# A change to a kernel

A Trainium2 kernel in Tile for eight cores. Each change is traced through the code before it is run; then its result is given, and at the end why.

## The inputs

From the reference program:

~~~python
D_MODEL = 1024
BATCH = 1
SEQ = 1024
DEPTH = 4
N_MIXERS = 3
BLOCK_Q = 128
EPS = 1e-6
GLA_HEADS = 4
GLA_KEY_DIM = D_MODEL // 2
GLA_VAL_DIM = D_MODEL
GLA_DK = GLA_KEY_DIM // GLA_HEADS
GLA_DV = GLA_VAL_DIM // GLA_HEADS
GLA_GATE_RANK = 16
GLA_GATE_NORMALIZER = 16.0
GLA_CHUNK = 64
GLA_IN = 2 * GLA_KEY_DIM + 2 * GLA_VAL_DIM + GLA_GATE_RANK
MLA_HEADS = 16
MLA_Q_RANK = 256
MLA_KV_RANK = 128
MLA_NOPE = 128
MLA_ROPE = 64
MLA_V = 128
MLA_WIDTH = MLA_HEADS * MLA_V
MLA_IN = MLA_Q_RANK + MLA_KV_RANK + MLA_ROPE + MLA_WIDTH
ROPE_THETA = 10000.0
SB_HEADS = 16
SB_HEAD_DIM = 64
SB_WIDTH = SB_HEADS * SB_HEAD_DIM
SB_IN = 4 * SB_WIDTH
N_GLA_LAYERS = (DEPTH + 2) // 3
N_MLA_LAYERS = (DEPTH + 1) // 3
N_SB_LAYERS = DEPTH // 3
kernel_name = "interleaved_gla_mla_stickbreaking_trunk"
_drawn_inputs = setup_float32
def setup_float32(seed: int = 0) -> dict:
    key = jax.random.key(0)
    ks = jax.random.split(key, 20)
    def w(k, shape, fan_in):
        return jax.random.normal(k, shape, jnp.float32) * (fan_in ** -0.5)
    def gain(k, shape):
        return 1.0 + 0.01 * jax.random.normal(k, shape, jnp.float32)
    nA, nB, nC = N_GLA_LAYERS, N_MLA_LAYERS, N_SB_LAYERS
    return {
        "x": jax.random.normal(ks[0], (BATCH, SEQ, D_MODEL), jnp.float32),
        "norm_g": gain(ks[1], (DEPTH, D_MODEL)),
        "final_g": gain(ks[2], (D_MODEL,)),
        "gla_w_in": w(ks[3], (nA, D_MODEL, GLA_IN), D_MODEL),
        "gla_w_gate2": w(ks[4], (nA, GLA_GATE_RANK, GLA_KEY_DIM), GLA_GATE_RANK),
        "gla_b_gate": 0.1 * jax.random.normal(ks[5], (nA, GLA_KEY_DIM), jnp.float32),
        "gla_norm_g": gain(ks[6], (nA, GLA_DV)),
        "gla_w_out": w(ks[7], (nA, GLA_VAL_DIM, D_MODEL), GLA_VAL_DIM),
        "mla_w_in": w(ks[8], (nB, D_MODEL, MLA_IN), D_MODEL),
        "mla_q_norm_g": gain(ks[9], (nB, MLA_Q_RANK)),
        "mla_kv_norm_g": gain(ks[10], (nB, MLA_KV_RANK)),
        "mla_w_uq": w(ks[11], (nB, MLA_Q_RANK, MLA_HEADS * (MLA_NOPE + MLA_ROPE)), MLA_Q_RANK),
        "mla_w_ukv": w(ks[12], (nB, MLA_KV_RANK, MLA_HEADS * (MLA_NOPE + MLA_V)), MLA_KV_RANK),
        "mla_w_out": w(ks[13], (nB, MLA_WIDTH, D_MODEL), MLA_WIDTH),
        "sb_w_in": w(ks[14], (nC, D_MODEL, SB_IN), D_MODEL),
        "sb_w_out": w(ks[15], (nC, SB_WIDTH, D_MODEL), SB_WIDTH),
    }
def setup_float32(seed=0):
    import zlib
    import numpy as np
    out = dict(_drawn_inputs(seed))
    spreads = {}
    factors = {'norm_g': 2.99,
     'final_g': 5.568,
     'gla_norm_g': 6.571,
     'mla_q_norm_g': 8.0,
     'mla_kv_norm_g': 8.0}
    for name, (base, spread) in spreads.items():
        noise = np.random.default_rng([zlib.crc32(name.encode()), seed]).standard_normal(out[name].shape)
        drawn = base * np.exp(spread * noise) if base else spread * noise
        out[name] = __import__('jax').numpy.asarray(drawn.astype(out[name].dtype))
    for name, factor in factors.items():
        out[name] = (out[name] * factor).astype(out[name].dtype)
    return out
def setup_inputs():
    return {k: jnp.asarray(v).astype(jnp.bfloat16) for k, v in setup_float32(0).items()}
~~~

## The kernel

This version passes the check below. Parts that the changes do not touch are left out, as marked.

~~~python
import contextlib
import numpy as np
import ml_dtypes
import concourse.bass as bass
from concourse import mybir
from concourse.libnrt import PhysicalAddress, get_dma_mask_from_physical
from concourse.replica_groups import logical_to_physical_core_id
DT = mybir.dt.bfloat16
H = mybir.dt.float16
F32 = mybir.dt.float32
AF = mybir.ActivationFunctionType
ALU = mybir.AluOpType
AX = mybir.AxisListType
G8 = [list(range(8))]
MESH = ("core_a", "core_b", "hbm")
# ... lines 16 to 53 stand in the diff
    return {
        "x": (None, MESH, None),
        "mla_w_uq": (None, None, MESH),
        "mla_w_ukv": (None, None, MESH),
    }
def _bf(a):
    return np.ascontiguousarray(a).astype(ml_dtypes.bfloat16)
def _consts():
    i = np.arange(128)
    s, t = i[:, None], i[None, :]
    ident = np.eye(128)
# ... lines 65 to 72 left out
    sb_neg = np.where(t <= s, NEG, 0.0)
    ntri = np.where(s >= t, -1.0, 0.0)
    nones = -np.ones((128, 128))
    mend = -(s > t).astype(np.float64) / 16.0
    packed = np.concatenate([ident, 0.5 * ident, m1, cm, mla_neg, sb_neg, ntri, nones, mend, m2], axis=1)
# ... lines 78 to 84 left out
    tab_t = 192.0 ** -0.5 * np.concatenate([np.tile(c64.T, (2, 1)), np.tile(s64.T, (2, 1))], axis=1)
    id16 = np.concatenate([ident, 0.5 * ident, 512.0 * ident, 8.0 * ident], axis=1)
    return _bf(packed), tab_tok.astype(np.float16), tab_t.astype(np.float16), id16.astype(np.float16)
class K:
    pass
# ... lines 90 to 99 left out
def _build(tc, nc, ins, out, wp, ap, kp):
# ... lines 101 to 106 left out
    cur = K()
    @contextlib.contextmanager
    def banks(n1, n2, ns=0):
        with tc.psum_pool(name="ps", bufs=1, reuse_waits="tile") as pp:
            cur.pp, cur.n1, cur.n2, cur.ns = pp, n1, n2, ns
            yield
    def b1(shape, dt=F32):
        return cur.pp.tile(shape, dt, name="b1", tag="b1", bufs=cur.n1)
    def bs(shape, dt=F32):
        return cur.pp.tile(shape, dt, name="bs", tag="bs", bufs=cur.ns)
    def b2(shape, dt=F32):
        return cur.pp.tile(shape, dt, name="b2", tag="b2", bufs=cur.n2)
# ... lines 119 to 122 left out
    def preload(func):
        nc.scalar.activation(dumo[:], dummy[:], func)
    preload(AF.Softplus)
# ... lines 126 to 129 left out
    ident, _, m1, cm, mla_neg, sb_neg, ntri, nones, mend = (cst[:, 128 * i:128 * i + 128] for i in range(9))
    m2 = cst[:, 1152:1160]
    ident16, hident, xident, oident = (cst16[:, 128 * i:128 * i + 128] for i in range(4))
# ... lines 133 to 163 left out
    def s2(i, shape, dt=DT):
        return kp.tile(shape, dt, name=f"s2_{i}", tag=f"s2_{i}", bufs=1)
# ... lines 166 to 169 left out
    def load_gla(j, w):
        win = ins["gla_w_in"][j].rearrange("(k p) n -> p k n", p=128)
        w.a = wp.tile([128, 8, 16], DT, name="gla_a", tag="gla_a")
        small = nc.sync
        small.dma_start(out=w.a[:], in_=win[:, :, 3072:3088])
        w.g2 = wp.tile([17, 512], DT, name="gla_g2", tag="gla_g2")
        small.dma_start(out=w.g2[0:16], in_=ins["gla_w_gate2"][j])
        small.dma_start(out=w.g2[16:17], in_=ins["gla_b_gate"][j:j + 1, :])
        w.gn = wp.tile([128, 256], DT, name="gla_gn", tag="gla_gn")
        w.part = [None] * 4
        for i, lo, n in ((1, 512, 512), (2, 1024, 1024), (0, 0, 512), (3, 2048, 1024)):
            t = wp.tile([128, 8, n], DT, name=f"gla_w{i}", tag=f"gla_w{i}")
            st = 1024 // n
            for k in range(0, 8, st):
                wload(out=t[:, k:k + st], in_=win[:, k:k + st, lo:lo + n])
            w.part[i] = t
            if i == 2 and j == 0:
                wload(out=cst[:, 0:1024], in_=d_pack[:, 0:1024])
            if i == 3:
                nc.sync.dma_start(out=w.gn[:], in_=ins["gla_norm_g"][j:j + 1, :].to_broadcast([128, 256]))
# ... lines 190 to 242 left out
    def load_sb_qkv(w):
# ... lines 244 to 252 left out
        for i in range(2):
            w.v.append(wp.tile([128, 8, 512], DT, name=f"sb_v{i}", tag=f"gla_w{i}"))
# ... lines 255 to 264 left out
    wg0 = K()
    load_gla(0, wg0)
# ... lines 267 to 270 left out
    ws = K()
# ... lines 272 to 274 left out
    def rstd_of(ssq, n, width, eps=EPS):
        ms = kp.tile([128, n], F32, name="ms", tag="ms", bufs=4)
        nc.vector.tensor_scalar(ms[:], ssq, 1.0 / width, eps, op0=ALU.mult, op1=ALU.add)
# ... lines 278 to 280 left out
    def warm(n):
        p = b1([128, 512])
        for i in range(n):
            nc.tensor.matmul(p[:], ident16, cst16[:], start=i == 0, stop=i == n - 1)
    class Norm:
        def __init__(self, gb, slot=None):
            self.gb = gb
            self.ssq = kp.tile([128, 3], F32, name="ssq", tag="ssq")
            self.xg = kp.tile([128, 1024], H, name="xg", tag="xg", bufs=1)
            self.junk = kp.tile([128, 512], DT, name="junk", tag="junk", bufs=1)
            self.part = kp.tile([128, 1], F32, name="part", tag="part")
            if slot is not None:
                self.raw = s2(slot, [128, 8, 128], H)
        def piece(self, i, add, gain=None):
            o, n = SPL[i]
            sl = slice(o, o + n)
            if gain is None:
                gain = self.gb[:, sl]
            if add is not None:
                nc.vector.tensor_tensor(out=x[:, sl], in0=x[:, sl], in1=add, op=ALU.add)
# ... lines 301 to 303 left out
            nc.scalar.activation(self.junk[:, 0:n], src, AF.Square, scale=1.0 / 512, accum_out=self.ssq[:, i:i + 1])
            nc.vector.scalar_tensor_tensor(out=self.xg[:, sl], in0=src, scalar=0.0625, in1=gain,
                                           op0=ALU.mult, op1=ALU.mult)
            if i == 2:
                nc.vector.scalar_tensor_tensor(out=self.part[:], in0=self.ssq[:, 0:1], scalar=EPS / 256,
                                               in1=self.ssq[:, 1:2], op0=ALU.add, op1=ALU.add)
        def tr(self, i):
            o, n = SPL[i]
            c, m = o // 128, n // 128
            pt = b1([128, m, 128], H)
            for k in range(m):
                nc.tensor.transpose(pt[:, k], self.xg[:, 128 * (c + k):128 * (c + k) + 128], ident16)
            if i == 0:
                nc.scalar.copy(self.raw[:, c:c + m], pt[:])
            else:
                nc.vector.tensor_copy(self.raw[:, c:c + m], pt[:])
        def pieces(self, adds, gains=(None,) * 3):
            self.piece(0, adds[0], gains[0])
            self.piece(1, adds[1], gains[1])
            if self.raw is not None:
                self.tr(0)
            self.piece(2, adds[2], gains[2])
            if self.raw is not None:
# ... lines 327 to 329 left out
        def rstd(self):
            self.ms = kp.tile([128, 1], F32, name="ms", tag="ms", bufs=4)
            nc.vector.tensor_tensor(out=self.ms[:], in0=self.ssq[:, 2:3], in1=self.part[:], op=ALU.add)
            self.r = kp.tile([128, 1], F32, name="nrstd", tag="nrstd")
            nc.gpsimd.tensor_tensor(out=self.r[:], in0=self.ms[:], in1=nhalf[:, 0:1], op=ALU.pow)
        def last(self):
            self.tr(2)
            self.dg = kp.tile([128, 128], H, name="ndg", tag="dg", bufs=4)
            nc.vector.tensor_scalar(self.dg[:], ident16, self.r[:], None, op0=ALU.mult)
        def rows(self):
            p = b1([128, 128])
# ... lines 341 to 350 stand in the diff
    def transpose_to(dst, src, n):
        for c in range(0, n, 4):
            m = min(4, n - c)
            pt = b1([128, m, 128], H)
            for i in range(m):
                nc.tensor.transpose(pt[:, i], src[:, 128 * (c + i):128 * (c + i) + 128], ident16)
            if c % 8 == 0:
                nc.vector.tensor_copy(dst[:, c:c + m], pt[:])
            else:
                nc.scalar.copy(dst[:, c:c + m], pt[:])
    def out_proj(lhs, w, groups, gb, slot):
        po = [b1([128, 512]) for _ in range(3)]
        last = groups[-1][-1]
        first = groups[0][0]
        nm = Norm(gb, slot)
        for ks in groups:
            for i, (o, n) in enumerate(SPL):
                for k in ks:
                    nc.tensor.matmul(po[i][:, 0:n], lhs(k), w(k)[:, o:o + n], start=k == first, stop=k == last)
        nm.pieces([po[i][:, 0:n] for i, (o, n) in enumerate(SPL)])
        return nm
    def gla(nm, w, gb, early, slot, hook):
# ... lines 373 to 380 left out
        coll = tc.collective(replica_groups=G8, shared_outs=[rcv[:], sin[:]], sems=2)
        cc = coll.__enter__()
        raw = nm.raw
        pk = b1([128, 512])
        def kmm(ks):
            for k in ks:
                nc.tensor.matmul(pk[:], raw[:, k], w.part[1][:, k], start=k == 0, stop=k == 7)
        nm.last()
        kmm(range(8))
        pa = b1([16, 128])
# ... lines 391 to 397 stand in the diff
        def vmm(o, n, ks):
            if o not in pv:
                pv[o] = b1([128, n])
            for k in ks:
                nc.tensor.matmul(pv[o][:], raw[:, k], w.part[2][:, k, o:o + n], start=k == 0, stop=k == 7)
            if ks[-1] == 7:
                nc.scalar.activation(v[:, o:o + n], pv[o][:], AF.Copy, scale=nm.r[:])
        vmm(0, 512, range(0, 3))
        pz = b1([128, 512])
        nc.tensor.matmul(pz[:], alT[:], w.g2[:], start=True, stop=True)
        sp = s2(10, [128, 512], H)
        nc.scalar.activation(sp[:], pz[:], AF.Softplus, scale=-1.0)
        vmm(0, 512, range(3, 7))
# ... lines 411 to 416 left out
        nc.scalar.activation(ed[:], pd[:], AF.Exp)
        eaux = kp.tile([128, 4, 8], F32, name="eaux", tag="eaux", bufs=1)
        nc.scalar.activation(eaux[:], paux[:], AF.Exp)
        kdec = s2(11, [128, 512], H)
        nc.vector.scalar_tensor_tensor(out=kdec[:], in0=pk[:], scalar=nm.r[:], in1=ed[:], op0=ALU.mult, op1=ALU.mult)
        vmm(0, 512, range(7, 8))
# ... lines 423 to 427 left out
        vmm(512, 256, range(8))
        vmm(768, 256, range(8))
# ... lines 430 to 445 left out
        n = cc.remote_dma_broadcast_einops(rcv[:], snd[:], remote_sem=cc.sems[0], rearrange="R p S c -> S p R c")
        cc.wait_inc(cc.sems[0], n, acquire=[rcv[:]])
        nc.vector.tensor_scalar(cq[:], pc[:], 42.0, -42.0, op0=ALU.min, op1=ALU.max)
        nc.scalar.activation(em[:], cq[:], AF.Exp, scale=-1.0)
        nc.scalar.activation(ep[:], cq[:], AF.Exp)
        pkT, pqT = b1([128, 4, 128]), b1([128, 4, 128])
        for i, p in ((1, pkT), (0, pqT)):
            for h in range(4):
                for k in range(8):
                    nc.tensor.matmul(p[:, h], w.part[i][:, k, 128 * h:128 * h + 128], hT[:, k],
                                     start=k == 0, stop=k == 7)
        kf = s2(16, [128, 4, 128], F32)
        nc.vector.tensor_tensor(out=kf[:], in0=pkT[:], in1=em[:], op=ALU.mult)
# ... lines 459 to 463 left out
        nc.gpsimd.tensor_tensor(out=kx[:, 0], in0=kf[:, :, 0:64],
                                in1=eaux[:, :, 4:5].to_broadcast([128, 4, 64]), op=ALU.mult)
        nc.gpsimd.tensor_tensor(out=klo[:, 0], in0=kf[:], in1=khi[:, 0], op=ALU.subtract)
        nc.vector.tensor_copy(snd2[:, 1], rcvb[:, 0, 0:128])
        for r in range(2, 8):
            for e in range(2):
                sl = slice(64 * e, 64 * e + 64)
                nc.vector.scalar_tensor_tensor(out=snd2[:, r, sl], in0=snd2[:, r - 1, sl],
                                               scalar=rcv[:, r - 1, 64:65], in1=rcvb[:, r - 1, sl],
                                               op0=ALU.mult, op1=ALU.add)
        n = cc.remote_dma_broadcast_einops(sin[:], snd2[:], remote_sem=cc.sems[1], rearrange="R p S c -> S p R c")
        cc.wait_inc(cc.sems[1], n, acquire=[sin[:]])
# ... lines 476 to 486 left out
        sgT = s2(4, [128, 8, 128], H)
        pgs = {}
        gates = []
        def gate(m0, n):
            for m in range(m0, m0 + n):
# ... lines 492 to 497 left out
                if m - c == 3:
                    th = s2(5, [128, 4, 128], H) if c == 0 else s2(11, [128, 4, 128], H)
# ... lines 500 to 508 left out
        def gate_ends():
            while gates:
                c, th, p = gates.pop(0)
# ... lines 512 to 539 left out
        ogT = kp.tile([128, 8, 128], H, name="ogT", tag="hT")
# ... lines 541 to 553 left out
        rs.append(rstd_of(gssq[:, 0:2], 2, 256.0))
        squares(1)
        og_of(0)
        rs.append(rstd_of(gssq[:, 2:4], 2, 256.0))
# ... lines 558 to 562 left out
        if early == 4:
            warm(3)
        pts = [b1([128, 4, 128]) for _ in range(2)]
        for k in range(8):
            nc.tensor.matmul(pts[k // 4][:, k % 4], og[:, 128 * k:128 * k + 128], dgs[k // 2][:], start=True, stop=True)
        for b in range(2):
            nc.vector.tensor_tensor(out=ogT[:, 4 * b:4 * b + 4], in0=pts[b][:], in1=sgT[:, 4 * b:4 * b + 4], op=ALU.mult)
        warm(4)
        return out_proj(lambda k: ogT[:, k], lambda k: w.out[:, k], [list(range(8))], gb, slot)
    def gate_T(hT, wgt, c, dst):
        pg = b1([128, 4, 128])
        for i in range(4):
            for k in range(8):
                nc.tensor.matmul(pg[:, i], wgt[:, k, 128 * (c + i):128 * (c + i) + 128], hT[:, k],
                                 start=k == 0, stop=k == 7)
        th = s2(11 + (c // 4) % 2, [128, 4, 128], H)
        nc.scalar.activation(th[:], pg[:], AF.Tanh, scale=0.5)
        def end():
            nc.vector.scalar_tensor_tensor(out=dst, in0=th[:], scalar=1.0, in1=pg[:], op0=ALU.add, op1=ALU.mult)
        return end
    def mla(nm, w):
        latT = wp.tile([128, 4, 8, 128], H, name="latT", tag="gla_w1")
        coll = tc.collective(replica_groups=G8, shared_outs=[latT[:]], sems=2)
        cc = coll.__enter__()
# ... lines 587 to 589 left out
        def lmm(p, o, ks):
            for k in ks:
                nc.tensor.matmul(p[:], nm.raw[:, k], w.lat[:, k, o:o + 256], start=k == 0, stop=k == 7)
        nm.last()
# ... lines 594 to 596 left out
        nc.vector.tensor_scalar(epx[:], nm.ms[:], EPS, None, op0=ALU.mult)
# ... lines 598 to 601 left out
        sgT = [s2(15 + i, [128, 8, 128], H) for i in range(2)]
        def lat_T(a):
            pt = b2([128, 2, 128], H)
            for i in range(2):
                o = 256 * a + 128 * i
                nc.tensor.transpose(pt[:, i], lat[:, o:o + 128], ident16)
            if a:
                nc.scalar.copy(lsnd[:, 2:4], pt[:])
            else:
                nc.vector.tensor_copy(lsnd[:, 0:2], pt[:])
        nc.scalar.activation(junk[:, 0:128], plA[:, 0:128], AF.Square, accum_out=ssq[:, 1:2])
        nc.scalar.activation(junk[:], plB[:], AF.Square, accum_out=ssq[:, 0:1])
        nm.rows()
        rA = rstd_of(ssq[:, 1:2], 1, 128.0, epx[:])
        for t, o in ((t1, 0), (t2, 64)):
            nc.vector.scalar_tensor_tensor(out=t[:], in0=plA[:, 128 + o:192 + o], scalar=nm.r[:], in1=w.tok[:, o:o + 64],
                                           op0=ALU.mult, op1=ALU.mult)
        for i in range(2):
            nc.vector.tensor_tensor(out=lat[:, 384 + 64 * i:448 + 64 * i], in0=t1[:], in1=t2[:], op=ALU.add)
        nc.vector.scalar_tensor_tensor(out=lat[:, 256:384], in0=plA[:, 0:128], scalar=rA[:], in1=w.gkv[:],
                                       op0=ALU.mult, op1=ALU.mult)
# ... lines 623 to 629 stand in the diff
            n = cc.remote_dma_broadcast_einops(latT[:, 2 * i:2 * i + 2], lsnd[:, 2 * i:2 * i + 2],
                                               remote_sem=cc.sems[i], repeat="R p k t -> S p k R t")
        for i in (1, 0):
            cc.wait_inc(cc.sems[i], n, acquire=[latT[:, 2 * i:2 * i + 2]])
        coll.__exit__(None, None, None)
        cfg.behind = cc.last_trigger
        load_mla_rest(w)
        load_sb_qkv(ws)
        load_gain(3)
        lt = latT[:].rearrange("p k r t -> p k (r t)")
# ... lines 640 to 644 left out
        vv = [s2(13 + i, [128, 4, 256], H) for i in range(2)]
        wv = w.ukv[:].rearrange("p (h x) -> p h x", h=2)[:, :, 128:256]
        rec, osnds = [], []
        for h in range(2):
            osnds.append(s2(9 + 2 * h, [128, 8, 128], H))
            rec.append(s2(10 + 2 * h, [128, 8, 128], H))
        T_KV, T_Q = 1.2, 2.8
        COL = 0.000513
        ops = []
        def op(fn, durs, deps=(), **kw):
            o = Op(fn, durs, deps, **kw)
            ops.append(o)
            return o
        def copy(dst, src, scale=None):
            def fn(eng):
                if eng == "act":
                    if scale is None:
                        nc.scalar.copy(dst(), src())
                    else:
                        nc.scalar.mul(dst(), src(), scale)
                elif scale is None:
                    nc.vector.tensor_copy(dst(), src())
                else:
                    nc.vector.tensor_scalar(dst(), src(), scale, None, op0=ALU.mult)
            return fn
        def evac(n, dst, src, dep, scale=None, prio=0, engs=("act", "dve")):
            durs = {"act": 0.055 + 0.00083 * n, "dve": 0.07 + 0.00104 * n}
            o = op(copy(dst, src, scale), {e: durs[e] for e in engs}, [dep], prio=prio)
            dep.frees.append(o)
            return o
        def mm_k(h, c, t):
            def fn(eng):
# ... lines 677 to 679 left out
            return fn
        def mm_v(i, t):
            def fn(eng):
# ... lines 683 to 687 left out
            return fn
        def mm_q(wt, o, c, t):
            def fn(eng):
# ... lines 691 to 693 left out
            return fn
        KP = [[None] * 2 for _ in range(2)]
        QP = [[None] * 2 for _ in range(2)]
        QR = [[None] * 2 for _ in range(2)]
        VP = [None] * 4
        def add_k(h, c, prio):
            t = K()
            o = op(mm_k(h, c, t), {"pe": 512 * COL}, acq="b1", after=T_KV, prio=prio)
            KP[h][c] = evac(512, lambda: kn[h][:, 512 * c:512 * c + 512], lambda: t.p[:], o, prio=prio)
        def add_v(i, prio):
            t = K()
# ... lines 705 to 710 left out
        def add_rope(c, prio):
# ... lines 712 to 714 left out
            for i, (wt, off) in enumerate(((w.qr, 0), (w.qs, 1024))):
                t = K()
                o = op(mm_q(wt, 0, c, t), {"pe": 1024 * COL}, acq="b1", after=T_Q, prio=prio)
                def mul(eng, t=t, i=i, off=off):
                    d = s2((6 if c else 8) - 1 + i, [128, 512], H)
                    setattr(ts, "ab"[i], d)
                    nc.vector.tensor_tensor(out=d[:], in0=t.p[:], in1=w.tab[:, off + 512 * c:off + 512 * c + 512], op=ALU.mult)
# ... lines 722 to 724 left out
            for h in range(2):
                def add(eng, h=h):
                    hs = slice(64 * h, 64 * h + 64)
# ... lines 728 to 746 left out
        def add_unit(u):
            h, i = units[u]
            nk = 128 * (i + 1)
            T = st[u]
            qs = slice(128 * i, 128 * i + 128)
            big = i > 3
            def scores(eng):
                T.ps = b2([128, 1024])
                for c in range(0, nk, 512):
                    e = min(nk, c + 512)
                    nc.tensor.matmul(T.ps[:, c:e], qn[h][:, qs], kn[h][:, c:e], start=True, stop=False)
                    nc.tensor.matmul(T.ps[:, c:e], qr[h][:, qs], lt[:, 3, c:e], start=False, stop=e != nk)
                nc.tensor.matmul(T.ps[:, nk - 128:nk], ident, mla_neg, start=False, stop=True)
            def rowmax(eng):
                T.nb = kp.tile([128, 1], F32, name="nb", tag="nb", bufs=4)
                nc.vector.tensor_reduce(T.nb[:], T.ps[:, 0:nk], axis=AX.X, op=ALU.max, negate=True)
            def expu(eng):
                T.pe = s2(5 + u % 2, [128, 1024], H)
                T.ls = kp.tile([128, 1], F32, name="ls", tag="ls", bufs=4)
                nc.scalar.activation(T.pe[:, 0:nk], T.ps[:, 0:nk], AF.Exp, bias=T.nb[:], accum_out=T.ls[:])
            def diag(eng):
                rc = kp.tile([128, 1], F32, name="rc", tag="rc", bufs=4)
                nc.vector.reciprocal(rc[:], T.ls[:])
                T.dg = kp.tile([128, 128], H, name="dg", tag="dg", bufs=4)
                nc.vector.tensor_scalar(T.dg[:], hident, rc[:], None, op0=ALU.mult)
            p = 10 * u
            ks = [KP[h][c] for c in range(2) if 512 * c < nk]
            T.s = op(scores, {"pe": COL * (2 * nk + 128)}, ks + [QP[h][i // 4], QR[h][i // 4]],
                     acq="b2", prio=p)
# ... lines 776 to 805 left out
            def pv(eng):
                T.po = b1([128, 128])
                for j in range(i + 1):
                    nc.tensor.matmul(T.po[:], vv[j // 4][:, j % 4, 128 * h:128 * h + 128], T.ptt[:, j],
                                     start=j == 0, stop=j == i)
            T.pv = op(pv, {"pe": COL * nk}, T.evs + VP, acq="b1", prio=p + 6)
            OE[h].append(evac(128, lambda: osnds[h][:, i], lambda: T.po[:], T.pv, prio=p + 7))
        for u in range(NU):
            add_unit(u)
        def gated(h):
            for i in range(2):
                nc.vector.tensor_tensor(out=rec[h][:, 4 * i:4 * i + 4], in0=rec[h][:, 4 * i:4 * i + 4],
                                        in1=sgT[i][:].rearrange("p (r h) t -> p r h t", h=2)[:, :, h], op=ALU.mult)
        def add_gate(m, after, prio):
            t = K()
            b, r = m // 8, m % 8
            def mm(eng):
                t.p = b1([128, 128])
                for k in range(8):
                    nc.tensor.matmul(t.p[:], w.g[b][:, k, 128 * r:128 * r + 128], hT[:, k], start=k == 0, stop=k == 7)
            def act(eng):
                t.th = kp.tile([128, 128], H, name="th1", tag="th1")
                nc.scalar.activation(t.th[:], t.p[:], AF.Tanh, scale=0.5)
            def end(eng):
                nc.vector.scalar_tensor_tensor(out=sgT[b][:, r], in0=t.th[:], scalar=1.0, in1=t.p[:],
                                               op0=ALU.add, op1=ALU.mult)
            o = op(mm, {"pe": 0.53}, acq="b1", after=after, prio=prio, pen=0.05)
            a = op(act, {"act": 0.17}, [o] + gates[-1:], prio=prio + 1)
            e = op(end, {"dve": 0.21}, [a], prio=prio + 1)
            o.frees.append(e)
            gates.append(e)
        gates = []
        by_head = [[], []]
        for n, m in enumerate((0, 2, 1, 3, 4, 6, 8, 10, 12, 14, 5, 7, 9, 11, 13, 15)):
            add_gate(m, 0.0 if m < 4 else 7.0 + 3.2 * ((m - 4) // 4), 500 + 2 * n)
            by_head[m % 2].append(gates[-1])
        def add_out(c, dep):
            t = K()
            def mm(eng):
# ... lines 845 to 847 left out
            def add(eng):
                nc.vector.tensor_tensor(out=x[:, c:c + 256], in0=x[:, c:c + 256], in1=t.p[:], op=ALU.add)
            o = op(mm, {"pe": 1.05}, [dep], acq="b1", prio=600, pen=0.3)
            o.frees.append(op(add, {"dve": 0.34}, [o], prio=601))
        for h in range(2):
            def exchange(eng, h=h):
                with tc.collective(replica_groups=G8, shared_outs=[rec[h][:]], sems=1) as cc:
                    n = cc.remote_dma_broadcast_einops(rec[h][:], osnds[h][:], remote_sem=cc.sems[0],
                                                       rearrange="R p S t -> S p R t")
                    cc.wait_inc(cc.sems[0], n, acquire=[rec[h][:]])
            xo = op(exchange, {"pool": 0.1}, OE[h], delay=2.5)
            if h == 1:
                op(lambda eng: gated(1), {"dve": 0.7}, [xo] + by_head[1], prio=400)
            else:
                g0 = op(lambda eng: gated(0), {"dve": 0.7}, [xo] + by_head[0], prio=400)
# ... lines 863 to 865 left out
        run_ops(ops, {"b1": 4, "b2": 2})
        return rec, gated
    def mla_out(w, rec, gated, gb):
        load_sb_out(ws)
        load_gla_out(wg1, 1, "slotC1")
        ks = [2 * r + 1 for r in range(8)]
        return out_proj(lambda k: rec[k % 2][:, k // 2], lambda k: w.out[k // 2][:, k % 2], [ks], gb, 9)
    def sbk(nm, w, gb):
        rk, rq, rv = s2(3, [128, 8, 128], H), s2(2, [128, 8, 128], H), s2(13, [128, 8, 128], H)
        def exchange(dst, src):
            with tc.collective(replica_groups=G8, shared_outs=[dst[:]], sems=1) as cc:
                n = cc.remote_dma_broadcast_einops(dst[:], src[:], remote_sem=cc.sems[0], rearrange="R p S t -> S p R t")
                cc.wait_inc(cc.sems[0], n, acquire=[dst[:]])
        preload(AF.Softplus)
        snd = s2(4, [128, 8, 128], H)
        pks = [b1([128, 4, 128]) for _ in range(2)]
        def kmm(i, ks):
            for k in ks:
                nc.tensor.matmul(pks[i // 4][:, i % 4], w.k[:, k, 128 * i:128 * i + 128], nm.raw[:, k],
                                 start=k == 0, stop=k == 7)
        nm.last()
# ... lines 887 to 893 stand in the diff
            if c == 0:
                for i in range(5, 8):
                    kmm(i, range(8))
        exchange(rk, snd)
        snd = s2(14, [128, 8, 128], H)
        for c in (0, 4):
            p = b1([128, 4, 128])
            for i in range(4):
                for k in range(8):
                    nc.tensor.matmul(p[:, i], w.q[:, k, 128 * (c + i):128 * (c + i) + 128], hT[:, k],
                                     start=k == 0, stop=k == 7)
            if c == 0:
                nc.scalar.mul(snd[:, c:c + 4], p[:], 0.125)
            else:
# ... lines 908 to 920 stand in the diff
        sps = [[None] * 8 for _ in range(2)]
        acc = [[None] * 8 for _ in range(2)]
        for h in range(2):
            groups = [(0, 1), (2, 3, 4), (5, 6, 7)]
            for gi, g in enumerate(groups):
                n = sum(1024 - 128 * j for j in g)
                t = wp.tile([128, n], H, name=f"sp{h}{gi}", tag=f"slotD{4 + 2 * h + gi}") if gi < 2 else s2(h, [128, n], H)
                o = 0
                for j in g:
                    sps[h][j] = t[:, o:o + 1024 - 128 * j]
                    o += 1024 - 128 * j
            for gi, g in enumerate([(0, 1), (2, 3, 4, 5, 6)]):
                n = sum(896 - 128 * j for j in g)
                t = wp.tile([128, n], H, name=f"acc{h}{gi}", tag=f"slotD{2 * h + gi}")
                o = 0
                for j in g:
                    acc[h][j] = t[:, o:o + 896 - 128 * j]
                    o += 896 - 128 * j
# ... lines 939 to 1032 stand in the diff
        nc.vector.memset(ones[:], 1.0)
        gp = [b1([128, 512]) for _ in range(2)]
        for c in range(2):
            nc.tensor.matmul(gp[c][:], ones[0:1], g0row[:, 512 * c:512 * c + 512], start=True, stop=True)
        nm = Norm(None, 13)
        nm.pieces([None] * 3, [gp[o // 512][:, o % 512:o % 512 + n] for o, n in SPL])
        nc.gpsimd.tensor_copy(x[:], xb[:])
        nm = gla(nm, wg0, gB[1], 0, 9, lambda: mla_swaps(wm))
    wg1 = K()
    with banks(4, 2):
        rec, gated = mla(nm, wm)
    with banks(8, 0):
        nm = mla_out(wm, rec, gated, gB[2])
    load_gain(4)
    with banks(6, 1):
        nm = sbk(nm, ws, gB[3])
    preload(AF.Softplus)
# ... lines 1050 to 1052 left out
    fin = K()
    def open_final():
        ya.extend(wp.tile([128, 8, w], DT, name=f"ya{i}", tag=f"slotD{i}") for i in range(NP))
        fin.coll = tc.collective(replica_groups=G8, shared_outs=[t[:] for t in ya], sems=NP)
        fin.cc = fin.coll.__enter__()
    with banks(8, 0):
        nm = gla(nm, wg1, gB[4], 4, None, open_final)
    y = kp.tile([128, 1024], DT, name="y", tag="h", bufs=1)
    nc.vector.tensor_scalar(y[:], nm.xg[:], nm.r[:], None, op0=ALU.mult)
    for arm in tc.SwitchCoreId([mybir.EngineType.Pool], n=512):
# ... lines 1063 to 1067 left out
        for i in range(NP):
            fin.cc.remote_dma(ya[i][:, rank], y[:, w * i:w * i + w], remote_sem=fin.cc.sems[i], pid=to.pnc,
                              routing_id=to.rid, dma_engine_mask=masks[rank])
        if rank == 0:
            for i in range(NP):
                fin.cc.wait_inc(fin.cc.sems[i], sum(bin(m).count("1") for m in masks), acquire=[ya[i][:]])
# ... lines 1074 to 1077 left out
~~~

## The check

Each version is built for the chip and then run in the instruction-level simulator with its race detector on. The run must end, and the outputs must be finite and agree with the reference within bounds. A version can fail by a data race, a semaphore race, a deadlock, NaN or inf, wrong values, a read of memory that it has not written, or a refusal by the build. The simulator fills memory that was never written with NaN and refuses most reads of bytes that still belong to an earlier tile. Tile gives a tile its slot at its first write; tiles of one tag take their slots in the order in which the code first writes them, while other ready work may be reordered; a deadlock over slots is found when the kernel is built.

## Change 1, to the kernel above

~~~diff
--- before.py
+++ after.py
@@ -16,38 +16,47 @@
 EPS = 1e-6
 NEG = -1e30
 class Op:
-    def __init__(self, fn, durs, deps=(), acq=None, prio=0, delay=0.0, after=0.0, pen=0.0):
-        self.fn, self.durs, self.deps, self.acq = fn, durs, list(deps), acq
-        self.prio, self.delay, self.after, self.pen = prio, delay, after, pen
+    def __init__(self, fn, durs, deps=(), acq=None, prio=0, delay=0.0, after=0.0, pen=0.0, kind=128):
+        self.fn, self.durs, self.deps = fn, durs, list(deps)
+        self.acq = (acq, 1) if isinstance(acq, str) else acq
+        self.prio, self.delay, self.after, self.pen, self.kind = prio, delay, after, pen, kind
         self.frees, self.end, self.eng = [], None, None
 def run_ops(ops, slots):
     lat = lambda a, b: 0.0 if a == b else 0.2 if a == "pe" else 0.07
     free = {"pe": 0.0, "act": 0.0, "dve": 0.0, "pool": 0.0}
     held = {k: [None] * n for k, n in slots.items()}
     todo = list(ops)
+    kind = 128
+    def slot_end(h):
+        return max((f.end for f in h.frees), default=0.0) if h else 0.0
     while todo:
         best = None
         for op in todo:
             if any(d.end is None for d in op.deps):
                 continue
             ready = op.after
+            taken = []
             if op.acq is not None:
-                k = [i for i, h in enumerate(held[op.acq]) if h is None or all(f.end is not None for f in h.frees)]
-                if not k:
+                cls, n = op.acq
+                k = [i for i, h in enumerate(held[cls]) if h is None or all(f.end is not None for f in h.frees)]
+                if len(k) < n:
                     continue
-                ends = {i: max((f.end for f in held[op.acq][i].frees), default=0.0) if held[op.acq][i] else 0.0 for i in k}
-                slot = min(k, key=lambda i: ends[i])
-                ready = max(ready, ends[slot] + 0.07)
+                taken = sorted(k, key=lambda i: slot_end(held[cls][i]))[:n]
+                ready = max(ready, max(slot_end(held[cls][i]) for i in taken) + 0.07)
             for eng, dur in op.durs.items():
                 t = max([free[eng], ready] + [d.end + d.delay + lat(d.eng, eng) for d in op.deps])
+                if eng == "pe" and op.kind != kind:
+                    t += 0.11
                 key = (round((t + op.pen) / 0.04), op.prio, t + dur)
                 if best is None or key < best[0]:
-                    best = (key, op, eng, t, dur, slot if op.acq is not None else None)
-        _, op, eng, t, dur, slot = best
+                    best = (key, op, eng, t, dur, taken)
+        _, op, eng, t, dur, taken = best
         op.end, op.eng = t + dur, eng
         free[eng] = t + dur
-        if slot is not None:
-            held[op.acq][slot] = op
+        if eng == "pe":
+            kind = op.kind
+        for i in taken:
+            held[op.acq[0]][i] = op
         op.fn(eng)
         todo.remove(op)
 def input_shard_spec():
@@ -341,10 +350,10 @@
             nc.tensor.matmul(p[:], ones[:], self.dg[:], start=True, stop=True)
             rB = self.rB = ap.tile([128, 128], F32, name="rB", tag="rB")
             nc.scalar.copy(rB[:], p[:])
-        def norm_T(self, eng):
+        def norm_T(self, *engs):
             rB = self.rB
             hT = kp.tile([128, 8, 128], H, name="hT", tag="hT")
-            for c in (0, 4):
+            for c, eng in zip((0, 4), engs):
                 eng.tensor_tensor(out=hT[:, c:c + 4], in0=self.raw[:, c:c + 4],
                                         in1=rB[:].unsqueeze(1).to_broadcast([128, 4, 128]), op=ALU.mult)
             return hT
@@ -391,7 +400,7 @@
         for k in range(8):
             nc.tensor.matmul(pa[:], w.a[:, k], raw[:, k], start=k == 0, stop=k == 7)
         nm.rows()
-        hT = nm.norm_T(nc.gpsimd)
+        hT = nm.norm_T(nc.gpsimd, nc.gpsimd)
         nc.vector.tensor_tensor(out=alT[0:16], in0=pa[:], in1=nm.rB[0:16], op=ALU.mult)
         pv = {}
         v = s2(3, [128, 1024], H)
@@ -623,7 +632,7 @@
         rB = rstd_of(ssq[:, 0:1], 1, 256.0, epx[:])
         nc.vector.scalar_tensor_tensor(out=lat[:, 0:256], in0=plB[:], scalar=rB[:], in1=w.gq[:],
                                        op0=ALU.mult, op1=ALU.mult)
-        hT = nm.norm_T(nc.vector)
+        hT = nm.norm_T(nc.vector, nc.vector)
         lat_T(1)
         lat_T(0)
         for i in (1, 0):
@@ -887,7 +896,7 @@
         for i in range(5):
             kmm(i, range(8))
         nm.rows()
-        hT = nm.norm_T(nc.gpsimd)
+        hT = nm.norm_T(nc.gpsimd, nc.vector)
         for c in (0, 4):
             nc.vector.tensor_tensor(out=snd[:, c:c + 4], in0=pks[c // 4][:],
                                     in1=nm.rB[:].unsqueeze(1).to_broadcast([128, 4, 128]), op=ALU.mult)
@@ -908,13 +917,6 @@
                 nc.vector.tensor_scalar(snd[:, c:c + 4], p[:], 0.125, None, op0=ALU.mult)
         exchange(rq, snd)
         vsnd = s2(16, [128, 8, 128], H)
-        def vproj(c, ks, p):
-            for k in ks:
-                nc.tensor.matmul(p[:], hT[:, k], w.v[c][:, k], start=k == 0, stop=k == 7)
-            if ks[-1] == 7:
-                nc.vector.tensor_copy(vsnd[:, 4 * c:4 * c + 4], p[:].rearrange("p (a b) -> p a b", a=4))
-        pvg = b2([128, 2, 512])
-        vproj(0, range(8), pvg[:, 0])
         kT, qT = rk[:].rearrange("p r t -> p (r t)"), rq[:].rearrange("p r t -> p (r t)")
         vv = rv
         sgT = s2(15, [128, 8, 128], H)
@@ -939,94 +941,161 @@
         def chunks(j):
             lo = 128 * j
             return [(lo, 512), (512, 1024)] if lo < 512 else [(lo, 1024)]
-        def scores(j, c, e, stop):
-            pss = [b1([128, 512]) for _ in range(2)]
-            diag = c == 128 * j
+        T_QK = 3.3
+        COL = 0.000513
+        ops = []
+        def op(fn, durs, deps=(), **kw):
+            o = Op(fn, durs, deps, **kw)
+            ops.append(o)
+            return o
+        zero = nc.gpsimd.to_reg(0.0)
+        def causal(t):
+            nc.gpsimd.affine_select(out=t, in_=t, pattern=[[1, 128]], base=0, channel_multiplier=-1,
+                                    compare_op=ALU.is_gt, fill=zero)
+        def scores(T, j, c, e, stop):
+            T.p = [b1([128, 512]) for _ in range(2)]
             for h in range(2):
                 hs = slice(64 * h, 64 * h + 64)
-                nc.tensor.matmul(pss[h][:, 0:e - c], kT[hs, 128 * j:128 * j + 128], qT[hs, c:e],
-                                 start=True, stop=stop and not diag)
-            if diag:
-                for h in range(2):
-                    nc.tensor.matmul(pss[h][:, 0:128], ident, sb_neg, start=False, stop=stop)
-            return pss
-        pga = []
-        def gate_mm(m):
-            if not pga:
-                pga.append(b1([128, 512]))
-            for k in range(8):
-                nc.tensor.matmul(pga[0][:, 128 * m:128 * m + 128], w.g[:, k, 128 * m:128 * m + 128], hT[:, k],
-                                 start=k == 0, stop=k == 7)
-        fill = [lambda i=i: vproj(1, range(2 * i, 2 * i + 2), pvg[:, 1]) for i in range(4)]
-        fill += [lambda m=m: gate_mm(m) for m in range(4)]
+                nc.tensor.matmul(T.p[h][:, 0:e - c], kT[hs, 128 * j:128 * j + 128], qT[hs, c:e], start=True, stop=stop)
+        V = K()
+        vops = []
+        for c in range(2):
+            for i in range(2):
+                def vmm(eng, c=c, i=i):
+                    if c == i == 0:
+                        V.p = b2([128, 2, 512])
+                    for k in range(4 * i, 4 * i + 4):
+                        nc.tensor.matmul(V.p[:, c], hT[:, k], w.v[c][:, k], start=k == 0, stop=k == 7)
+                vops.append(op(vmm, {"pe": 1.05}, vops[-1:], acq="b2" if c == i == 0 else None, prio=500 + len(vops)))
+            def vev(eng, c=c):
+                nc.vector.tensor_copy(vsnd[:, 4 * c:4 * c + 4], V.p[:, c].rearrange("p (a b) -> p a b", a=4))
+            vops[0].frees.append(op(vev, {"dve": 0.61}, [vops[-1]], prio=5))
+        def vx(eng):
+            exchange(rv, vsnd)
+            load_gla(1, wg1)
+        vdone = op(vx, {"pool": 0.1}, vops[0].frees, delay=2.6)
+        G = [K(), K()]
+        gops = [[], []]
+        for m in range(8):
+            def gmm(eng, m=m):
+                if m % 4 == 0:
+                    G[m // 4].p = b1([128, 4, 128])
+                for k in range(8):
+                    nc.tensor.matmul(G[m // 4].p[:, m % 4], w.g[:, k, 128 * m:128 * m + 128], hT[:, k],
+                                     start=k == 0, stop=k == 7)
+            g = gops[m // 4]
+            g.append(op(gmm, {"pe": 0.53}, (gops[0] + gops[1])[-1:], acq="b1" if m % 4 == 0 else None,
+                        after=2.5, prio=600 + m))
+        SP = {}
+        AC = {}
+        soft = []
+        n1 = 0
         for j in range(7, -1, -1):
             lo = 128 * j
-            if j == 3:
-                exchange(rv, vsnd)
-                load_gla(1, wg1)
+            SP[j] = [[], []]
             for c, e in chunks(j):
-                pss = scores(j, c, e, True)
-                if fill:
-                    fill.pop(0)()
+                T = K()
+                o = op(lambda eng, T=T, j=j, c=c, e=e: scores(T, j, c, e, True), {"pe": COL * (e - c)},
+                       acq=("b1", 2), after=T_QK, prio=10 * n1, kind=64)
                 for h in range(2):
-                    nc.scalar.activation(sps[h][j][:, c - lo:e - lo], pss[h][:, 0:e - c], AF.Softplus)
+                    def sf(eng, T=T, j=j, c=c, e=e, h=h, lo=lo):
+                        nc.scalar.activation(sps[h][j][:, c - lo:e - lo], T.p[h][:, 0:e - c], AF.Softplus)
+                    f = op(sf, {"act": 0.07 + 0.00083 * (e - c)}, [o], prio=10 * n1 + 1)
+                    o.frees.append(f)
+                    soft.append(f)
+                    SP[j][h].append(f)
+                    if c == lo:
+                        SP[j][h].append(op(lambda eng, h=h, j=j: causal(sps[h][j][:, 0:128]), {"pool": 0.3}, [f],
+                                           prio=10 * n1 + 2))
+                n1 += 1
             if j < 7:
                 for h in range(2):
-                    nc.gpsimd.tensor_copy(acc[h][j][:, 0:128], sps[h][j + 1][:, 0:128])
-                    if j < 6:
+                    def ac0(eng, h=h, j=j):
+                        nc.gpsimd.tensor_copy(acc[h][j][:, 0:128], sps[h][j + 1][:, 0:128])
+                    def ac1(eng, h=h, j=j):
                         nc.vector.tensor_tensor(out=acc[h][j][:, 128:], in0=sps[h][j + 1][:, 128:],
                                                 in1=acc[h][j + 1], op=ALU.add)
-        for f in fill:
-            f()
-        pot = b2([128, 1024])
-        th = s2(12, [128, 4, 128], H)
+                    AC[j, h] = [op(ac0, {"pool": 0.25}, SP[j + 1][h], prio=10 * n1 + 3)]
+                    if j < 6:
+                        AC[j, h].append(op(ac1, {"dve": 0.07 + 0.0006 * (768 - 128 * j)}, SP[j + 1][h] + AC[j + 1, h],
+                                           prio=10 * n1 + 3))
+        table = op(lambda eng: preload(AF.Exp), {"act": 1.4}, soft, prio=900)
+        for b in range(2):
+            t = K()
+            def th(eng, b=b, t=t):
+                t.th = s2(11 + b, [128, 4, 128], H)
+                nc.scalar.activation(t.th[:], G[b].p[:], AF.Tanh, scale=0.5)
+            def end(eng, b=b, t=t):
+                nc.vector.scalar_tensor_tensor(out=sgT[:, 4 * b:4 * b + 4], in0=t.th[:], scalar=1.0, in1=G[b].p[:],
+                                               op0=ALU.add, op1=ALU.mult)
+            a = op(th, {"act": 0.48}, [table, gops[b][-1]], prio=950)
+            gops[b][0].frees.append(op(end, {"dve": 0.61}, [a], prio=950))
         pairs = [(j, c, e) for j in range(8) for c, e in chunks(j)]
-        def full_scores(j, c, e):
+        osnd = s2(9, [128, 8, 128], H)
+        P = K()
+        pvs = []
+        evs = []
+        for u, (j, c, e) in enumerate(pairs):
             lo = 128 * j
-            pss = scores(j, c, e, False)
+            n = e - c
+            T = K()
             accl = max(c, lo + 128)
             has = j < 7 and accl < e
+            q = 1000 + 10 * u
+            def tails(eng, T=T, j=j, c=c, e=e, lo=lo, accl=accl, has=has):
+                if c == lo:
+                    for h in range(2):
+                        nc.tensor.matmul(T.p[h][:, 0:128], ident, sb_neg, start=False, stop=False)
+                for h in range(2):
+                    nc.tensor.matmul(T.p[h][:, 0:e - c], ntri, sps[h][j][:, c - lo:e - lo], start=False, stop=not has)
+                if has:
+                    for h in range(2):
+                        nc.tensor.matmul(T.p[h][:, accl - c:e - c], nones, acc[h][j][:, accl - lo - 128:e - lo - 128],
+                                         start=False, stop=True)
+            s_op = op(lambda eng, T=T, j=j, c=c, e=e: scores(T, j, c, e, False), {"pe": COL * n}, acq=("b1", 2), prio=q,
+                      kind=64, after=T_QK)
+            s_op.deps += soft
+            t_op = op(tails, {"pe": COL * (2 * n + (2 * (e - accl) if has else 0) + (256 if c == lo else 0))},
+                      [s_op] + [f for h in range(2) for f in SP[j][h] + (AC[j, h] if j < 7 else [])], prio=q + 1)
+            T.a = [None, None]
+            aops = []
             for h in range(2):
-                nc.tensor.matmul(pss[h][:, 0:e - c], ntri, sps[h][j][:, c - lo:e - lo], start=False, stop=not has)
-            if has:
+                def ex(eng, T=T, h=h, n=n, u=u):
+                    T.a[h] = s2(5 + 2 * h + u % 2, [128, 512], H)
+                    nc.scalar.activation(T.a[h][:, 0:n], T.p[h][:, 0:n], AF.Exp)
+                x_op = op(ex, {"act": 0.07 + 0.00083 * n}, [t_op, table] + ([pvs[u - 2]] if u > 1 else []), prio=q + 2)
+                s_op.frees.append(x_op)
+                aops.append(x_op)
+            def pv(eng, T=T, j=j, c=c, e=e):
+                if j == 0 and c == 0:
+                    P.o = b2([128, 8, 128])
                 for h in range(2):
-                    nc.tensor.matmul(pss[h][:, accl - c:e - c], nones, acc[h][j][:, accl - lo - 128:e - lo - 128],
-                                     start=False, stop=True)
-            return pss
-        AHEAD = 2
-        osnd = s2(9, [128, 8, 128], H)
-        def o_evac(c):
-            nc.vector.tensor_scalar(osnd[:, 4 * c:4 * c + 4],
-                                    pot[:, 512 * c:512 * c + 512].rearrange("p (a b) -> p a b", a=4),
-                                    0.5, None, op0=ALU.mult)
-        queue = [full_scores(*p) for p in pairs[:AHEAD]]
-        for u, (j, c, e) in enumerate(pairs):
-            pss = queue.pop(0)
-            aT = [s2(5 + 2 * h + u % 2, [128, 512], H) for h in range(2)]
-            for h in range(2):
-                nc.scalar.activation(aT[h][:, 0:e - c], pss[h][:, 0:e - c], AF.Exp)
-            if u == 0:
-                nc.scalar.activation(th[:].rearrange("p a b -> p (a b)"), pga[0][:], AF.Tanh, scale=0.5)
-                nc.vector.scalar_tensor_tensor(out=sgT[:, 0:4].rearrange("p a b -> p (a b)"),
-                                               in0=th[:].rearrange("p a b -> p (a b)"), scalar=1.0, in1=pga[0][:],
-                                               op0=ALU.add, op1=ALU.mult)
-            if u + AHEAD < len(pairs):
-                queue.append(full_scores(*pairs[u + AHEAD]))
-            for h in range(2):
-                nc.tensor.matmul(pot[64 * h:64 * h + 64, c:e], vv[:, j, 64 * h:64 * h + 64], aT[h][:, 0:e - c],
-                                 start=j == 0, stop=j == (3 if e == 512 else 7))
-            if j == 3 and e == 512:
-                o_evac(0)
+                    for i in range(c // 128, e // 128):
+                        nc.tensor.matmul(P.o[:, i, 64 * h:64 * h + 64], T.a[h][:, 128 * i - c:128 * i - c + 128],
+                                         rv[:, j, 64 * h:64 * h + 64], start=j == 0 and h == 0 and i == c // 128,
+                                         stop=(j, h, i) in ((3, 1, 3), (7, 1, 7)))
+            pvs.append(op(pv, {"pe": 2 * (n // 128) * 0.034}, aops + [vdone] + pvs[-1:], prio=q + 4,
+                          acq="b2" if u == 0 else None))
+            if (j, e) in ((3, 512), (7, 1024)):
+                b = j // 4
+                def oev(eng, b=b):
+                    if eng == "dve":
+                        nc.vector.tensor_scalar(osnd[:, 4 * b:4 * b + 4], P.o[:, 4 * b:4 * b + 4], 0.5, None, op0=ALU.mult)
+                    else:
+                        nc.scalar.mul(osnd[:, 4 * b:4 * b + 4], P.o[:, 4 * b:4 * b + 4], 0.5)
+                evs.append(op(oev, {"dve": 0.61, "act": 0.48}, [pvs[-1]], prio=q + 5))
+                pvs[0].frees.append(evs[-1])
+        run_ops(ops, {"b1": 6, "b2": 1})
+        assert len(evs) == 2
         orcv = s2(10, [128, 8, 128], H)
-        o_evac(1)
-        with tc.collective(replica_groups=G8, shared_outs=[orcv[:]], sems=1) as cc:
-            n = cc.remote_dma_broadcast_einops(orcv[:], osnd[:], remote_sem=cc.sems[0], rearrange="R p S t -> S p R t")
-            cc.wait_inc(cc.sems[0], n, acquire=[orcv[:]])
-        gate_T(hT, w.g, 4, sgT[:, 4:8])()
-        warm(6)
+        exchange(orcv, osnd)
+        warm(9)
         ogT = kp.tile([128, 8, 128], H, name="sogT", tag="hT")
         for c in (0, 4):
-            nc.vector.tensor_tensor(out=ogT[:, c:c + 4], in0=orcv[:, c:c + 4], in1=sgT[:, c:c + 4], op=ALU.mult)
+            pt = b1([128, 4, 128], H)
+            for i in range(4):
+                nc.tensor.transpose(pt[:, i], orcv[:, c + i], ident16)
+            nc.vector.tensor_tensor(out=ogT[:, c:c + 4], in0=pt[:], in1=sgT[:, c:c + 4], op=ALU.mult)
         return out_proj(lambda k: ogT[:, k], lambda k: w.out[:, k], [list(range(8))], gb, 13)
     with banks(8, 0):
         ones = ap.tile([128, 128], H, name="ones")
~~~

### Trace

1. Hunks in order.
- `Op`/`run_ops`: `acq` becomes a (class, count) pair, `kind` adds 0.11 of modelled PE time, `taken` replaces `slot`.
- `norm_T(*engs)`: one engine per half of `hT`; three call sites pass two engines.
- `sbk`: `vproj`, `pvg`, `gate_mm`, `pga`, `pot` and the `AHEAD` queue go. V, gates, scores, sums and PV become ops over b1 (6 slots) and b2 (1).
- The first-pass mask moves from a PE add of `sb_neg` to `affine_select` on `sps`.
- PV output turns over: `P.o[:, i, 64h:64h+64]`, start flag on one matmul per bank.
- `orcv` is now transposed before gating; gate halves use `s2_11` and `s2_12`.

2. `run_ops` with the old `mla` arguments: `acq="b1"` becomes `("b1", 1)`, None stays None and gives `taken = []`. With n=1, `sorted(...)[:1]` picks the earliest end, as `min` did. All kinds are 128 there, so no penalty arises. `mla` emits as before.

3. `norm_T`: `zip((0, 4), engs)` needs two engines or half of `hT` stays unwritten. The printed calls pass `(gpsimd, gpsimd)`, `(vector, vector)` and `(gpsimd, vector)`. Operands `raw`, `rB` and `hT` are SBUF tiles, legal for both engines, all starting at partition 0. Both halves are written.

4. PSUM space: `banks(6, 1)` gives 6 × 2 KiB plus one b2 of 4 KiB, that is 6 + 2 = 8 banks. `V.p` [128, 2, 512] F32 and `P.o` [128, 8, 128] F32 are 4 KiB each and share the b2 slot. `pvs[0]` asks for b2, free only when both `vev` ops have been emitted (`vops[0].frees`), and it also depends on `vdone`. The slot passes on cleanly.

5. Can b1 slots deadlock? G[0] and G[1] hold one each until `end`, which needs `table`, which needs all `soft`. That leaves 4 slots, two score pairs. Pass one: a pair is freed by its two softplus ops, which need nothing more. Pass two: `s_op.deps += soft`, and equal readiness goes to the lower `prio`, so pairs are taken in u order; pair u is freed by its exps, which need `t_op`, `table` and `pvs[u-2]`. `pvs[u-2]` needs older exps and `vdone`. No cycle arises. Frees are appended before `run_ops`, so no empty list frees a slot early. Emission order is thus one in which every slot is released earlier in the program. The old code held `pga` across many b1 tiles, so slots are not a strict ring.

6. `s2_5` to `s2_8` have one buffer each: u=0 and u=2 share `s2_5`. `x_op` for u=2 waits for `pvs[0]`, so the old reader is emitted before the new first write. For u=11, `pvs[9]` serves the same way.

7. The mask. `sps[h][j][:, 0:128]` has key s on the partition and query t on the free axis. `base=0, channel_multiplier=-1, pattern=[[1,128]]` gives t − s, kept where > 0, else 0. `sb_neg` is NEG where t <= s, whose softplus was 0: the same set. Only the chunk with `c == lo` gets it. The tile is SBUF fp16, so GpSimd may touch it. The accumulation copies and the tails list `SP[j][h]`, which includes the causal op. The fill register's acceptance by the builder is not shown.

8. Accumulated sums: `acc[5][:, 128:]` = `sps[6][:, 128:]` (128 wide) + `acc[6]` (896 − 768 = 128). For j=0: `sps[1]` is 896 wide, so 768, and `acc[1]` is 768. Both widths agree. j=6 skips `ac1`, its `acc` being 128 wide and fully written by `ac0`. `ac1` depends on `AC[j+1, h]`.

9. Tails: j=3, c=384, e=512 gives `accl=512`, `has` False, so `ntri` stops. j=7: `has` False. j=0, c=512: accl=512, acc columns 384 to 896, in range. Score starts come before each tail by `[s_op]`, and each pair has its own banks.

10. PV flags: does one start per bank serve four column blocks and two heads? `P.o` block i is 512 bytes, so i=0..3 are bank one and i=4..7 bank two. At j=0, c=0 the start is on h=0, i=0; at c=512 on h=0, i=4. The PSUM page of the Trainium skill says `first_mm` clears the written bits of the whole 2 KiB bank over the quadrants written, and a later matmul without it overwrites where the bit is clear. So i=1, h=0 (columns 128 to 191) overwrites at j=0 and adds at j=1. Columns are disjoint, outputs cover all 128 partitions. `pvs[-1:]` chains emission, and the skill's PSUM page has matmuls land in issue order. Within u=0 the start on h=0, i=0 is emitted first. Stops fall at (3,1,3) and (7,1,7), the last writers.

11. Evacuation: `oev` for b=0 follows (3, 384, 512), reading bank one while PE goes on with bank two. No bank is shared. b=1 follows the last PV. `vev` c=0 likewise reads the bank that c=1 does not write.

12. Layout: previously `osnd` was channel × block × token; now token × block × channel. The exchange "R p S t -> S p R t" delivers token × core × channel, and transposing each `orcv[:, c + i]` gives channel × token as `sgT` expects. `pt` is fp16 like `orcv` and `ident16`; pairs of two-byte outputs are aligned. The 0.5 factor stays.

13. Gate: block `G[b].p[:, m % 4]` completes its eight matmuls before the next start, since the gops are chained; a later start clears bits, not finished data. `th` waits for the last gop of its bank.

14. `vx`: `load_gla(1, wg1)` reuses tags `gla_w0` and `gla_w1`, held by `w.v`; all `vmm` ops precede it. `w.g` is still read later, and the old version also read it after that load, in `gate_T`; its tag is not one of those refilled. Pool may sit in `wait_inc` here; `vsnd` depends on no later Pool op, so the peers' sends arrive.

15. Forecast: no certain fault was found. The riskiest new access is the start-less write to `P.o`, closed by `start=j == 0 and h == 0 and i == c // 128` with the chain `pvs[-1:]`. Residual doubt rests on the fill register. A pass is expected.

Verdict before the run: it passes the check (chance of passing: 77 in 100).

### Result

The version passed the check.

## Why change 1 passed

A near version produced NaN or inf:

~~~text
concourse.bass_interp.WorkerFailure: Worker process crashed during simulation: 1 (exit code 1), 4 (exit code 1), 5 (exit code 1), 6 (exit code 1), 7 (exit code 1), 8 (exit code 1)
Worker 1 raised bass_rust.NonfiniteError: s2_5_2127 has 866 nonfinite elements, 5.28564453125%
(The other workers' errors are in this exception's `raised`, and on stderr.)
~~~

From that version to this one:

~~~diff
--- before.py
+++ after.py
@@ -1044,4 +1044,7 @@
             q = 1000 + 10 * u
             def tails(eng, T=T, j=j, c=c, e=e, lo=lo, accl=accl, has=has):
+                if c == lo:
+                    for h in range(2):
+                        nc.tensor.matmul(T.p[h][:, 0:128], ident, sb_neg, start=False, stop=False)
                 for h in range(2):
                     nc.tensor.matmul(T.p[h][:, 0:e - c], ntri, sps[h][j][:, c - lo:e - lo], start=False, stop=not has)
@@ -1053,5 +1056,5 @@
                       kind=64, after=T_QK)
             s_op.deps += soft
-            t_op = op(tails, {"pe": COL * (2 * n + (2 * (e - accl) if has else 0))},
+            t_op = op(tails, {"pe": COL * (2 * n + (2 * (e - accl) if has else 0) + (256 if c == lo else 0))},
                       [s_op] + [f for h in range(2) for f in SP[j][h] + (AC[j, h] if j < 7 else [])], prio=q + 1)
             T.a = [None, None]
@@ -1064,6 +1067,4 @@
                 s_op.frees.append(x_op)
                 aops.append(x_op)
-                if c == lo:
-                    aops.append(op(lambda eng, T=T, h=h: causal(T.a[h][:, 0:128]), {"pool": 0.3}, [x_op], prio=q + 3))
             def pv(eng, T=T, j=j, c=c, e=e):
                 if j == 0 and c == 0:
@@ -1072,5 +1073,6 @@
                     for i in range(c // 128, e // 128):
                         nc.tensor.matmul(P.o[:, i, 64 * h:64 * h + 64], T.a[h][:, 128 * i - c:128 * i - c + 128],
-                                         rv[:, j, 64 * h:64 * h + 64], start=j == 0, stop=j == i)
+                                         rv[:, j, 64 * h:64 * h + 64], start=j == 0 and h == 0 and i == c // 128,
+                                         stop=(j, h, i) in ((3, 1, 3), (7, 1, 7)))
             pvs.append(op(pv, {"pe": 2 * (n // 128) * 0.034}, aops + [vdone] + pvs[-1:], prio=q + 4,
                           acq="b2" if u == 0 else None))
~~~

The exposed place is the second-pass diagonal. `affine_select` now zeroes `sps` where t <= s, so for those entries `ntri` sums only zeros and `acc` starts after the diagonal block: the exponent stays the raw score. `nc.tensor.matmul(T.p[h][:, 0:128], ident, sb_neg, start=False, stop=False)` adds -1e30 first, so `Exp` gives 0.

The near version lacks those matmuls and applies `causal` to `T.a` only after `Exp` has written it. A score above about 11.09 then exceeds fp16's 65504 and becomes inf. The message fits: 866 / 0.0528564 is 16384, a 128 × 128 view of `s2_5`, the h=0 even-u tile. The access is not named; by its 128-wide view it is likely the read in `causal(T.a[h][:, 0:128])`, since a check on what `Exp` writes would have met the 512-wide view of u=0 first. With gains near 2.99 the scores spread about 9, so some 11% of the 8256 masked entries, about 900, would overflow. The rule comes from code and number format; the message's tile, view and count agree with it.

The near version's `start=j == 0` on every PV matmul is a second fault: by the PSUM skill page each start clears the whole bank's bits, so later adds overwrite. Its effect was not run; one start per bank prevents it here.

On a chip. No chip run of this version is shown, and a pass in the simulator leaves that open.

The trace in hindsight. Step 10 settled the PV flags correctly. No step asked what `Exp` meets in the masked triangle: step 7 treats the first-pass mask only, and step 9 checks widths and stops without naming `sb_neg`'s job, so the near version's actual failure was left unexamined. Step 14 is false in "Pool may sit in `wait_inc` here": without `block_collective=True` it executes nothing and holds no engine; later accesses of `rv` wait for the count. Its remark on `w.g` rests on a left-out tag. Step 5's "slots are not a strict ring" is inferred. The pass settles, for the build and the simulator, the fill register, the slot deadlock and the order inside PV.

To carry over. When a mask moves from before a nonlinearity to after it, or its earlier use zeroes the terms that damped the masked entries, check that the masked inputs still fit the output dtype through the `Exp`. When several column blocks share a PSUM bank on the same quadrants and are still to be added to after another block starts, check that only the first matmul of the bank carries the start flag.
